# Transformer layer with RWKV and gated delta-rule mixing and gated feed-forward

A Trainium2 kernel in raw Bass, and a series of changes to it. Each change is traced through the code, then its result is given.

The kernel normalises and transposes the input, projects it through `w_in`, and mixes it in `NU` = 16 units of 128 columns. It then applies `w_out` and a gated feed-forward block. Each engine has its own program per block: the sync engine streams weights into `raw`, the scalar and vector engines split them into `hi` and `lo` quanta, and the tensor engine multiplies these into PSUM. While unit u is mixed, the `fill` calls project unit u + 1, and `take_out` copies each finished pass from PSUM to `pu`. Step semaphores, with one count per name and unit, order the engines, and DMA semaphores that rise by 16 count the loads.

## The inputs

The reference program's inputs, by name, type and shape:

~~~text
x: float32 [1, 256, 2048]
norm_mix_pre: float32 [1, 2048]
norm_mix_post: float32 [1, 2048]
norm_ffn_pre: float32 [1, 2048]
norm_ffn_post: float32 [1, 2048]
w_in: float32 [1, 2048, 18912]
rwkv_mix: float32 [1, 6592]
rwkv_w0: float32 [1, 2048]
rwkv_w2: float32 [1, 96, 2048]
rwkv_a0: float32 [1, 2048]
rwkv_a2: float32 [1, 96, 2048]
rwkv_g2: float32 [1, 256, 2048]
rwkv_k_k: float32 [1, 2048]
rwkv_k_a: float32 [1, 2048]
rwkv_r_k: float32 [1, 32, 64]
rwkv_ln_w: float32 [1, 2048]
rwkv_ln_b: float32 [1, 2048]
gdn_conv_w: float32 [1, 4, 6144]
gdn_a_log: float32 [1, 16]
gdn_dt_bias: float32 [1, 16]
gdn_norm_w: float32 [1, 128]
w_out: float32 [1, 2048, 2048]
ffn_w_gate: float32 [1, 2048, 5632]
ffn_w_up: float32 [1, 2048, 5632]
ffn_w_down: float32 [1, 5632, 2048]
~~~

## The kernel

This version passes the check below. Parts that the changes do not touch are left out, as marked.

~~~python
from contextlib import ExitStack
import math
import numpy as np
import concourse.bass as bass
from concourse import mybir
F32 = mybir.dt.float32
F32R = mybir.dt.float32r
I32 = mybir.dt.int32
ALU = mybir.AluOpType
ACT = mybir.ActivationFunctionType
AX = mybir.AxisListType
P = 128
D = 2048
T = 256
NT = T // P
KC = D // P
NU = D // P
CH = 64
RH = 64
FF = 5632
FB = FF // 512
FKC = FF // P
LORA_W, LORA_A, LORA_G = 96, 96, 256
COL_LORA = 3 * D
COL_QKV = 3 * D + LORA_W + LORA_A + LORA_G
COL_Z = COL_QKV + 3 * D
COL_BETA = COL_Z + D
COL_GATE = COL_BETA + 32
NORM_EPS = 1e-6
GN_EPS = 64e-5
KAPPA = math.exp(-0.5)
PW = 384
QU = 24
QL = 16
(MIX_R, MIX_K, MIX_V, W0, A0, K_K, K_A, R_K) = range(8)
TAP = (8, 11, 16, 19)
NORM1, NORM2 = 14, 15
OMM, OKA, HW0, HA0 = 22, 25, 26, 27
NPAR = 28
# ... lines 40 to 47 left out
    def after(self, name, unit=0):
        return unit * self.n + self.names.index(name) + 1
    def step(self, name, ins):
        ins.then_inc(self.sem, self.at(name))
def rsqrt_names(tag):
    return [f"{tag}{i}" for i in range(11)]
def rsqrt(nc, dve, done, tag, unit, y, v, t):
    names = iter(rsqrt_names(tag))
    def step(ins):
        name = next(names)
        done.step(name, ins)
        dve.wait_ge(done.sem, done.after(name, unit))
# ... lines 60 to 65 left out
def build(nc, a, out):
    with ExitStack() as ctx:
        def sb(name, shape, dt=F32, c=ctx):
            return c.enter_context(nc.sbuf_tensor(name, shape, dt))
        def sem(name):
            return ctx.enter_context(nc.semaphore(name))
        ps = ctx.enter_context(nc.psum_tensor("ps", [P, 8, 512], F32))
# ... lines 73 to 88 left out
        mix_ctx = ctx.enter_context(ExitStack())
        def mb(name, shape, dt=F32):
            return sb(name, shape, dt, mix_ctx)
        raw = [mb(f"raw{i}", [P, 8, PW]) for i in range(3)]
        hi = [mb(f"hi{i}", [P, 2, PW], F32R) for i in range(2)]
        lo = [mb(f"lo{i}", [P, 2, PW], F32R) for i in range(2)]
        tlw = mb("tlw", [LORA_W, T])
        tla = mb("tla", [LORA_A, T])
        tlg = mb("tlg", [P, 2, T])
        bg = mb("bg", [P, NT, 2, NU])
        cum_up = mb("cum_up", [P, P])
        strict_up = mb("strict_up", [P, P])
        strict_lo = mb("strict_lo", [P, P])
        m4 = mb("m4", [P, 4, P])
        lev = mb("lev", [P, 7, P])
        ones = mb("ones", [P, 1])
        halves = mb("halves", [P, 1])
        headsel = mb("headsel", [P, 2])
        eps4 = mb("eps4", [P, 4])
        st_scale = mb("st_scale", [P, 6])
        st_eps = mb("st_eps", [P, 6])
        restart = mb("restart", [P, T])
        gnw = mb("gnw", [P, P])
        def columns(j, u):
            if j == 0:
                return [u * P, D + u * P, 2 * D + u * P]
            if j == 1:
                return [COL_QKV + u * P, COL_QKV + D + u * P, COL_QKV + 2 * D + u * P]
            return [COL_Z + u * P, COL_GATE + u * P, COL_GATE + D + u * P]
        def load_unit_weights(sp, u):
            for i in range(6):
                j, half = i // 2, i % 2
                fill = 4 + i
                sp.wait_ge(lo_ready, 24 * u + 4 * fill - 8)
                for seg, col in enumerate(columns(j, u)):
                    sp.dma_start(raw[fill % 3][:, :, seg * P:(seg + 1) * P],
                                 w_in3[:, 8 * half:8 * half + 8, bass.ds(col, P)]
# ... lines 126 to 135 left out
        def split_lo(dve, u, q, w=PW):
# ... lines 137 to 139 left out
            nc.vector.tensor_tensor(lo[q % 2][:, :, 0:w], raw[fill % 3][:, 2 * (q % 4):2 * (q % 4) + 2, 0:w],
                                    hi[q % 2][:, :, 0:w].bitcast(F32), ALU.subtract).then_inc(lo_ready, 1)
        def project(pe, u, q, w=PW):
            base = 0 if u is None else QL + QU * u
            j = q // 8
            if q % 8 == 0:
                if u is not None:
                    pe.wait_ge(pass_out, 3 * u + 2 + (0 if j == 0 else j - 1))
            pe.wait_ge(lo_ready, base + q + 1)
            for k in range(2):
# ... lines 150 to 157 left out
            last.then_inc(quantum_done, 1)
        def pass_columns(u, j):
            return 2 + 3 * u + j + 1
        G8 = range(KC // 2)
# ... lines 162 to 197 left out
        lnb = mb("lnb", [P, P])
        def load_lora(eng, u):
            eng.dma_start(w2s[:], a["rwkv_w2"][0][:, bass.ds(u * P, P)]).then_inc(lora_in, 16)
            eng.dma_start(a2s[:], a["rwkv_a2"][0][:, bass.ds(u * P, P)]).then_inc(lora_in, 16)
        def load_gate(eng, u):
            g2 = a["rwkv_g2"][0].rearrange("(k p) n -> p k n", p=P)
            eng.dma_start(g2s[:], g2[:, :, bass.ds(u * P, P)]).then_inc(gate_in, 16)
        def load_ln(eng, u):
            for dst, src in ((lnw, "rwkv_ln_w"), (lnb, "rwkv_ln_b")):
                eng.dma_start(dst[:], a[src][0][bass.ds(u * P, P)].partition_broadcast(P)).then_inc(ln_in, 16)
        N_SMALL = 21
        with ExitStack() as c1:
            def tb(name, shape, dt=F32):
                return sb(name, shape, dt, c1)
# ... lines 212 to 226 left out
            with nc.Block() as block:
                @block.sync
                def _(sp):
                    sp.dma_start(xt[:], a["x"][0].rearrange("(t p) n -> p t n", p=P)).then_inc(x_in, 16)
                    def rows(v):
                        return v.rearrange("(u p) -> u p", p=P)
                    mix = a["rwkv_mix"][0]
                    vecs = [mix[0:D], mix[D:2 * D], mix[2 * D:3 * D], a["rwkv_w0"][0], a["rwkv_a0"][0],
                            a["rwkv_k_k"][0], a["rwkv_k_a"][0], a["rwkv_r_k"][0].rearrange("h n -> (h n)")]
                    for i, v in enumerate(vecs):
                        sp.dma_start(prow[0][16 * i:16 * i + 16, :], rows(v)).then_inc(small_in, 16)
                    conv = a["gdn_conv_w"][0]
                    for i in range(2):
                        sp.dma_start(prow[1][48 * i:48 * i + 48, :], rows(conv[i])).then_inc(small_in, 16)
                        sp.dma_start(prow[2][48 * i:48 * i + 48, :], rows(conv[2 + i])).then_inc(small_in, 16)
                    sp.dma_start(prow[1][96:112, :], rows(a["norm_mix_pre"][0])).then_inc(small_in, 16)
                    sp.dma_start(prow[1][112:128, :], rows(a["norm_ffn_pre"][0])).then_inc(small_in, 16)
                    with nc.allow_non_contiguous_dma(reason="a few hundred single values"):
                        for i, (c0, n) in enumerate(lora_cols):
                            sp.dma_start(lmix[0:n, i:i + 1],
                                         mix[3 * D + c0:3 * D + c0 + n].rearrange("(p a) -> p a", a=1)
                                         ).then_inc(small_in, 16)
                    sp.dma_start(alog[:], a["gdn_a_log"][0].partition_broadcast(P)).then_inc(small_in, 16)
                    sp.dma_start(dtb[:], a["gdn_dt_bias"][0].partition_broadcast(P)).then_inc(small_in, 16)
                    sp.dma_start(gnw[:], a["gdn_norm_w"][0].partition_broadcast(P)).then_inc(small_in, 16)
                    load_lora(sp, 0)
                    load_gate(sp, 0)
                    load_ln(sp, 0)
                    for fill in range(4):
                        j, half = fill // 2, fill % 2
                        if fill >= 3:
                            sp.wait_ge(lo_ready, 4 * fill - 8)
                        segs = ([(0, COL_LORA, P), (P, COL_LORA + P, P), (2 * P, COL_LORA + 2 * P, P)] if j == 0
                                else [(0, COL_LORA + PW, 64), (64, COL_BETA, 16), (80, COL_BETA + 16, 16)])
                        for at, col, n in segs:
                            sp.dma_start(raw[fill % 3][:, :, at:at + n],
                                         w_in3[:, 8 * half:8 * half + 8, col:col + n]
                                         ).then_inc(weights_in[fill % 3], 16)
                @block.gpsimd
                def _(pool):
                    made = [0]
                    def chain(ins):
                        made[0] += 1
                        ins.then_inc(masks_made, 1)
                        pool.wait_ge(masks_made, made[0])
                    def keep(tile, pattern, base, cm, op=ALU.is_ge, fill=0.0):
                        chain(nc.gpsimd.affine_select(out=tile, in_=tile, compare_op=op, fill=fill, base=base,
                                                      pattern=pattern, channel_multiplier=cm))
                    def chunks(tile):
                        return tile.rearrange("p (b j) -> p b j", j=CH)
                    chain(nc.gpsimd.memset(ident[:], 0.0))
                    keep(ident[:], [[-1, P]], 0, 1, ALU.not_equal, 1.0)
                    for tile, base in ((cum_up, 0), (strict_up, -1)):
                        chain(nc.gpsimd.memset(tile[:], 1.0))
                        keep(chunks(tile[:]), [[CH, 2], [1, CH]], base, -1)
                        keep(chunks(tile[:]), [[-CH, 2], [0, CH]], 0, 1)
                    chain(nc.gpsimd.memset(strict_lo[:], 1.0))
                    keep(chunks(strict_lo[:]), [[-CH, 2], [-1, CH]], -1, 1)
                    keep(chunks(strict_lo[:]), [[CH, 2], [0, CH]], CH - 1, -1)
                    for i in range(6):
                        m = 1 << i
                        nb = P // (2 * m)
                        v = lev[:, i, :].rearrange("p (b e j) -> p b e j", e=2, j=m)
                        chain(nc.gpsimd.memset(lev[:, i, :], 0.0))
                        chain(nc.gpsimd.memset(v[:, :, 0, :], 1.0))
                        keep(v[:, :, 0, :], [[-2 * m, nb], [0, m]], -m, 1)
                        keep(v[:, :, 0, :], [[2 * m, nb], [0, m]], 2 * m - 1, -1)
                    v = lev[:, 6, :].rearrange("p (b e) -> p b e", e=2)
                    chain(nc.gpsimd.memset(lev[:, 6, :], 0.0))
                    keep(v[:, :, 1], [[-2, P // 2]], 0, 1, ALU.not_equal, 1.0)
                    chain(nc.gpsimd.memset(ones[:], 1.0))
                    chain(nc.gpsimd.memset(halves[:], 0.5))
                    chain(nc.gpsimd.memset(headsel[:], 1.0))
                    keep(headsel[:, 0:1], [[0, 1]], RH - 1, -1)
                    keep(headsel[:, 1:2], [[0, 1]], -RH, 1)
                    chain(nc.gpsimd.memset(restart[:], 1.0))
                    chain(nc.gpsimd.memset(restart[:].rearrange("p (c j) -> p c j", j=CH)[:, :, 0:1], 0.0))
                    nc.gpsimd.memset(eps4[:, 0:2], 1e-6)
                    nc.gpsimd.memset(eps4[:, 2:4], 4e-6)
                    nc.gpsimd.memset(st_scale[:, 0:4], 1.0 / RH)
                    nc.gpsimd.memset(st_scale[:, 4:6], 1.0 / P)
                    nc.gpsimd.memset(st_eps[:, 0:4], GN_EPS)
                    nc.gpsimd.memset(st_eps[:, 4:6], NORM_EPS)
                    for i, msk in enumerate((strict_up, cum_up, strict_up, cum_up)):
                        nc.gpsimd.tensor_copy(m4[:, i, :], msk[:])
                @block.scalar
                def _(act):
# ... lines 314 to 321 left out
                    for t in range(NT):
                        A.step(f"xs{t}", nc.scalar.activation(xt[:, t, :], xt[:, t, :], ACT.Copy,
                                                              scale=rx[:, t:t + 1]))
                    act.wait_ge(D_.sem, D_.after("par"))
                    transpose_x_act(act, A, Pe, NORM1)
                    for q in range(QL):
                        split_hi(act, None, q, PW if q < 8 else 96)
                    for j, w in ((0, PW), (1, 96)):
                        act.wait_ge(quantum_done, 8 * (j + 1))
                        for t in range(NT):
                            last = nc.scalar.activation(lp[:, t, PW * j:PW * j + w], ps[:, 4 + 2 * j + t, 0:w],
                                                        ACT.Copy)
                        last.then_inc(pass_out, 1)
                    act.wait_ge(Pe.sem, Pe.after("lora"))
                    act.wait_ge(D_.sem, D_.after("lomm3"))
# ... lines 337 to 343 left out
                    A.step("tlg", nc.scalar.activation(tlg[:], lf[:, 2:4, :], ACT.Tanh, scale=0.5))
                    act.wait_ge(pass_out, 2)
                    A.step("beta", nc.scalar.activation(bg[:, :, 0, :], lp[:, :, 448:464], ACT.Tanh, scale=0.5))
                    A.step("alog", nc.scalar.activation(alog[:], alog[:], ACT.Exp))
# ... lines 348 to 352 left out
                def _(dve):
                    A, D_, Pe = pre_act, pre_dve, pre_pe
                    def step(name, ins):
                        D_.step(name, ins)
                        dve.wait_ge(D_.sem, D_.after(name))
                    dve.wait_ge(A.sem, A.after("ss1"))
                    step("var", nc.vector.tensor_scalar(ss[:], ss[:], 1.0 / D, NORM_EPS, ALU.mult, ALU.add))
                    rsqrt(nc, dve, D_, "rs", 0, rx[:], ss[:], rt[:])
                    dve.wait_ge(Pe.sem, Pe.after("par"))
                    step("par", nc.vector.tensor_copy(par2[:, 0:352], ps[:, 0, 0:352]))
                    transpose_x_dve(dve, D_, A, NORM1)
                    for name, src, dst, num, f0, f1 in (("omm", MIX_R, OMM, 3, -1.0, 1.0), ("oka", K_A, OKA, 1, -1.0, 1.0),
                                                        ("hw0", W0, HW0, 1, 0.5, 0.0), ("ha0", A0, HA0, 1, 0.5, 0.0)):
                        step(name, nc.vector.tensor_scalar(par[:, dst:dst + num, :], par[:, src:src + num, :], f0, f1,
                                                           ALU.mult, ALU.add))
                    dve.wait_ge(small_in, 16 * N_SMALL)
                    for i, (_, n) in enumerate(lora_cols):
                        step(f"lomm{i}", nc.vector.tensor_scalar(lomm[0:n, i:i + 1], lmix[0:n, i:i + 1], -1.0, 1.0,
# ... lines 371 to 393 left out
                def _(pe):
                    A, D_, Pe = pre_act, pre_dve, pre_pe
                    pe.wait_ge(masks_made, 2)
                    pe.wait_ge(small_in, 16 * N_SMALL)
                    for i, nr in enumerate((P, P, 96)):
                        last = nc.tensor.transpose(ps[:, 0, P * i:P * i + nr], prow[i][0:nr, :], ident[0:nr, 0:nr])
                    Pe.step("par", last)
                    pe.wait_ge(D_.sem, D_.after("par"))
                    pe.wait_ge(A.sem, A.after("xs1"))
                    transpose_x_pe(pe, Pe, xt, D_)
                    pe.wait_ge(D_.sem, D_.after("lo7"))
                    for q in range(QL):
                        project(pe, None, q, PW if q < 8 else 96)
                    pe.wait_ge(pass_out, 2)
                    for i, (c0, n) in enumerate(lora_cols):
                        for t in range(NT):
                            last = nc.tensor.transpose(
                                ps[0:n, i // 2, (i % 2) * T + t * P:(i % 2) * T + (t + 1) * P],
                                lp[:, t, c0:c0 + n], ident[:])
                    Pe.step("lora", last)
        with ExitStack() as c2:
# ... lines 415 to 477 left out
            LV = range(5)
            CN = range(T // CH)
# ... lines 480 to 499 left out
            A, V, E, G = (Steps(act_sem, act_names), Steps(dve_sem, dve_names), Steps(pe_sem, pe_names),
                          Steps(pool_sem, pool_names))
            def cols(t):
                return slice(t * P, (t + 1) * P)
            def half(tile, m, odd):
                return tile.rearrange("p a (b e j) -> p a b e j", e=2, j=m)[:, :, :, odd, :]
            def half1(tile, m, odd):
                return tile.rearrange("p (b e j) -> p b e j", e=2, j=m)[:, :, odd, :]
            def mix_pe(pe, u, more):
                q_at = [0]
                def fill(n):
                    if more:
                        for _ in range(n):
                            project(pe, u + 1, q_at[0])
                            q_at[0] += 1
                def after(steps, name):
                    pe.wait_ge(steps.sem, steps.after(name, u))
                def mm(o, l, r, start=True, stop=True):
                    return nc.tensor.matmul(o, l, r, start=start, stop=stop, skip_group_check=True)
                pe.wait_ge(pass_out, pass_columns(u, 2))
                for i in range(3):
                    for t in range(NT):
                        last = nc.tensor.transpose(ps[:, i // 2, (i % 2) * T + t * P:(i % 2) * T + (t + 1) * P],
                                                   pu[:, t, i * P:(i + 1) * P], ident[:])
                E.step("tr1", last)
                for i in range(3):
                    for t in range(NT):
                        last = nc.tensor.transpose(ps[:, 2 + i // 2, (i % 2) * T + t * P:(i % 2) * T + (t + 1) * P],
                                                   pu[:, t, PW + i * P:PW + (i + 1) * P], ident[:])
                E.step("tr2", last)
                fill(3)
                pe.wait_ge(lora_in, 32 * u + 32)
                after(V, "sk")
                mm(ps[:, 0, 0:T], w2s[:], tlw[:])
                E.step("lora", mm(ps[:, 0, T:2 * T], a2s[:], tla[:]))
                fill(3)
                after(V, "silu")
                after(A, "sqq")
                for t in range(NT):
                    o = ps[:, 1, 8 * t:8 * t + 8]
                    mm(o[:, 0:2], sq[:, 0, cols(t)], headsel[:])
                    mm(o[:, 2:3], sq[:, 1, cols(t)], ones[:])
                    mm(o[:, 3:4], sq[:, 2, cols(t)], ones[:])
                    last = mm(o[:, 4:6], prod[:, cols(t)], headsel[:])
                E.step("norms", last)
# ... lines 545 to 646 left out
                E.step("mT", last)
            def take_out(act, u, j, mixing):
                act.wait_ge(quantum_done, QL + QU * u + 8 * (j + 1))
                if mixing is not None:
                    who, name = ((E, "tr1"), (E, "tr2"), (V, "gb"))[j]
                    act.wait_ge(who.sem, who.after(name, mixing))
                for t in range(NT):
                    last = nc.scalar.activation(pu[:, t, j * PW:(j + 1) * PW], ps[:, 4 + 2 * (j % 2) + t, 0:PW],
                                                ACT.Copy)
                last.then_inc(pass_out, 1)
            def mix_act(act, u, more):
                q_at = [0]
                def fill(n):
                    if more:
                        for _ in range(n):
                            split_hi(act, u + 1, q_at[0])
                            if q_at[0] in (9, 17):
                                take_out(act, u + 1, q_at[0] // 8 - 1, u)
                            q_at[0] += 1
                def after(steps, name):
                    act.wait_ge(steps.sem, steps.after(name, u))
                def fn(name, o, i, f=ACT.Copy, **kw):
                    A.step(name, nc.scalar.activation(o, i, f, **kw))
                act.wait_ge(pass_out, pass_columns(u, 2))
                fn("gates", thg, pu[:, :, 2 * PW:3 * PW], ACT.Tanh, scale=0.5)
                fill(3)
# ... lines 673 to 677 left out
                after(E, "tr2")
                for i, x in enumerate("qkv"):
                    fn(f"c{x}", qkv[:, i, :], ps[:, 2 + i // 2, (i % 2) * T:(i % 2 + 1) * T],
                       scale=up[:, TAP[3] + i:TAP[3] + i + 1])
                fill(3)
                after(E, "lora")
                fn("tw", sig[:], ps[:, 0, 0:T], ACT.Tanh, scale=0.5, bias=up[:, HW0:HW0 + 1])
                fn("ta", al[:], ps[:, 0, T:2 * T], ACT.Tanh, scale=0.5, bias=up[:, HA0:HA0 + 1])
                after(V, "kx")
                fn("sqk", sq[:, 0, :], kk[:], ACT.Square)
                fn("tq", th[:].rearrange("p (a b) -> p a b", a=3), qkv[:], ACT.Tanh, scale=0.5)
                after(V, "cex")
                fn("wex", wex[:], wex[:], ACT.Exp, scale=-KAPPA)
                fn("winv", winv[:], cum[:], ACT.Exp, scale=KAPPA)
                fn("winc", winc[:], cum[:], ACT.Exp, scale=-KAPPA)
                after(V, "silu")
                fn("sqq", sq[:, 1:3, :], qkv[:, 0:2, :], ACT.Square)
                fill(4)
                after(E, "rows")
                if more:
                    load_lora(act, u + 1)
                fn("egr", egr[:], ps[:, 3, 0:T], ACT.Exp)
                fn("ege", ege[:].rearrange("p a b -> p (a b)"), ps[:, 3, T:T + 4], ACT.Exp)
                after(V, "dl1")
                fn("edt", dd[:, :, 0, :], dd[:, :, 0, :], ACT.Exp)
                fn("edl", dd[:, :, 1, :], dd[:, :, 1, :], ACT.Exp, scale=-1.0)
                after(V, "rr")
                for h in range(2):
                    hp = slice(RH * h, RH * h + RH)
                    fn(f"ah{h}", arh[hp, h, :, :], ar[hp, :, :])
                fill(1)
                after(E, "tok")
                fn("v", vt[:].rearrange("p a b -> p (a b)"), ps[:, 1, 0:T])
                after(G, "uh")
                for t in range(NT):
                    fn(f"vb{t}", vb[:, t, :], ps[:, 1, T + t * P:T + (t + 1) * P], scale=uh[:, t:t + 1])
                fn("bk", bkt[:].rearrange("p a t b -> p (a t b)"), ps[:, 2, :])
                for t in range(NT):
# ... lines 716 to 719 left out
                for c in CN:
                    t, b = c // 2, c % 2
                    rb = slice(CH * b, CH * b + CH)
                    if c > 0:
                        fill(1)
                    after(E, f"c1_{c}")
                    fn(f"r{c}", rhs[:, 0, :], ps[:, 0, 0:P])
                    after(E, f"c2_{c}")
                    fn(f"un{c}", un[b][rb, :], ps[rb, 2, 0:P], scale=-1.0)
                    after(E, f"c4_{c}")
                    fn(f"y{c}", yy[rb, t, :], ps[rb, 2, P:2 * P])
                    fn(f"o{c}", oo[rb, t, :], ps[rb, 3, P:2 * P])
                fill(3)
                after(V, "yc")
                fn("ysq", sq[:, 0, :], yy[:].rearrange("p a b -> p (a b)"), ACT.Square)
                after(A, "o3")
                fn("osq", sq[:, 1, :], oo[:].rearrange("p a b -> p (a b)"), ACT.Square)
                if more:
                    after(E, "gate")
                    load_gate(act, u + 1)
                after(E, "mT")
                fn("mT", mixT[:, bass.ds(u, 1), :], ps[:, 1:2, 0:T])
                if more:
                    load_ln(act, u + 1)
                    take_out(act, u + 1, 2, u)
            def mix_dve(dve, u, more):
                q_at = [0]
                def fill(n):
                    if more:
                        for _ in range(n):
                            split_lo(dve, u + 1, q_at[0])
                            q_at[0] += 1
                def after(steps, name):
                    dve.wait_ge(steps.sem, steps.after(name, u))
                def done(name):
                    after(V, name)
                def tt(name, o, x, y, op=ALU.mult):
                    V.step(name, nc.vector.tensor_tensor(o, x, y, op))
                def ts(name, o, x, s1, s2, op0, op1=ALU.bypass):
                    if s2 is None:
                        V.step(name, nc.vector.tensor_scalar(o, x, s1, None, op0))
                    else:
                        V.step(name, nc.vector.tensor_scalar(o, x, s1, s2, op0, op1))
# ... lines 763 to 917 left out
                rsqrt(nc, dve, V, "r", u, rs[:], stt[:], rst[:])
                tt("yn", y4, y4, rs[:, 0:4].unsqueeze(2).to_broadcast([P, 4, RH]))
                dve.wait_ge(ln_in, 32 * u + 32)
                done("yn")
                tt("ylw", yy[:], yy[:], lnw[:].unsqueeze(1).to_broadcast([P, NT, P]))
                after(G, "bvb")
                done("ylw")
                tt("ybv", yy[:], yy[:], bv[:], ALU.add)
                after(E, "gate")
                done("ybv")
                tt("yg", yy[:], yy[:], ps[:, 0, 0:T].rearrange("p (a b) -> p a b", a=NT))
                done("yg")
                tt("yga", yy[:], yy[:], ga[:])
                after(G, "ogb")
                done("yga")
                tt("mix", yy[:], yy[:], oo[:], ALU.add)
            def mix_pool(pool, u, more):
                def after(steps, name):
                    pool.wait_ge(steps.sem, steps.after(name, u))
                def tt(name, o, x, y, op=ALU.mult):
                    G.step(name, nc.gpsimd.tensor_tensor(o, x, y, op))
                def clear(name, tile):
                    eye = ident[:].unsqueeze(1).to_broadcast([P, 6, P])
                    tt(name, tile[:], eye, eye, ALU.subtract)
                after(E, "tr1")
                clear("za", yb[0])
                clear("zb", yb[1])
                tt("up", up[:].unsqueeze(2), par[:, :, bass.ds(u, 1)], ones[:].unsqueeze(1).to_broadcast([P, NPAR, 1]))
                for t in range(NT):
                    last = nc.gpsimd.tensor_tensor(ub[:, t, :].unsqueeze(2), bg[:, t, :, bass.ds(u, 1)],
                                                   ones[:].unsqueeze(1).to_broadcast([P, 2, 1]), ALU.mult)
                G.step("ub", last)
                after(G, "ub")
                tt("uh", uh[:], ub[:, :, 0], halves[:].to_broadcast([P, NT]))
                after(A, "edl")
                for t in range(NT):
                    tt(f"dm{t}", dm[:, t, 0:2, :], dd[:, t, 0:1, :].to_broadcast([P, 2, P]), m4[:, 0:2, :])
                tt("dml", dm[:, :, 2, :], dd[:, :, 1, :], strict_lo[:].unsqueeze(1).to_broadcast([P, NT, P]))
                after(A, "v")
                for b in range(2):
                    rb = slice(CH * b, CH * b + CH)
                    after(G, ("dml", "vp0")[b])
                    tt(f"vp{b}", vp[b][rb, :, :], vt[rb, :, :], ones[rb, :].unsqueeze(1).to_broadcast([CH, NT, P]))
                after(G, "vp1")
                after(V, "bon")
                tt("bv", bv[:].rearrange("p t (h j) -> p t h j", h=2), vt[:].rearrange("p t (h j) -> p t h j", h=2),
                   bon[:].unsqueeze(3).to_broadcast([P, NT, 2, RH]))
                pool.wait_ge(ln_in, 32 * u + 32)
                after(G, "bv")
                tt("bvb", bv[:], bv[:], lnb[:].unsqueeze(1).to_broadcast([P, NT, P]), ALU.add)
                after(V, "l1")
                lt1 = lev[:, 6:7, :]
                tt("xtm", xt_[:, 0:4, :], tr[:, :, 0, :], lt1.to_broadcast([P, 4, P]))
                tt("xtg", xt_[:, 4:6, :], tg[:, :, 0, :], lt1.to_broadcast([P, 2, P]))
                after(G, "xtg")
                tt("xti", xt_[:], ident[:].unsqueeze(1).to_broadcast([P, 6, P]), xt_[:], ALU.subtract)
                for i in range(3):
                    after(E, f"X{i}")
                    clear(f"z{i}", yb[i % 2])
                after(V, "r10")
                tt("on", oo[:], oo[:], rs[:, 4:6].unsqueeze(2).to_broadcast([P, NT, P]))
                after(G, "on")
                tt("onw", oo[:], oo[:], gnw[:].unsqueeze(1).to_broadcast([P, NT, P]))
                after(G, "onw")
                tt("ogb", oo[:], oo[:], gb[:])
            with nc.Block() as block:
                @block.sync
                def _(sp):
                    load_unit_weights(sp, 0)
                    with sp.Fori(1, NU) as u:
                        load_unit_weights(sp, u)
                @block.gpsimd
                def _(pool):
                    for tile in (arh, vp[0], vp[1], un[0], un[1], vn[0], vn[1], st):
                        nc.gpsimd.memset(tile[:], 0.0)
                    with pool.Fori(0, NU - 1) as u:
                        mix_pool(pool, u, True)
                    mix_pool(pool, NU - 1, False)
                @block.scalar
                def _(act):
                    for q in range(QU):
                        split_hi(act, 0, q)
                        if q in (9, 17):
                            take_out(act, 0, q // 8 - 1, None)
                    take_out(act, 0, 2, None)
                    with act.Fori(0, NU - 1) as u:
                        mix_act(act, u, True)
                    mix_act(act, NU - 1, False)
                @block.vector
                def _(dve):
                    for q in range(QU):
                        split_lo(dve, 0, q)
                    with dve.Fori(0, NU - 1) as u:
                        mix_dve(dve, u, True)
                    mix_dve(dve, NU - 1, False)
                @block.tensor
                def _(pe):
                    for q in range(QU):
                        project(pe, 0, q)
                    with pe.Fori(0, NU - 1) as u:
                        mix_pe(pe, u, True)
                    mix_pe(pe, NU - 1, False)
        mix_ctx.close()
        CB = 512
        NB = D // CB
# ... lines 1023 to 1035 left out
        def stage_hi(act, s, n, src):
            if not (isinstance(n, int) and n < 2):
                act.wait_ge(s.used, n - 1)
            nc.scalar.activation(whi[s.par][:], src, ACT.Copy).then_inc(s.hi, 1)
            s.par ^= 1
        def stage_lo(dve, s, n, src):
            dve.wait_ge(s.hi, n + 1)
            nc.vector.tensor_tensor(wlo[s.par][:], src, whi[s.par][:].bitcast(F32), ALU.subtract).then_inc(s.lo, 1)
            s.par ^= 1
        def stage_mm(pe, s, n, left_hi, left_lo, o, first, last):
# ... lines 1046 to 1084 left out
        with ExitStack() as c3:
# ... lines 1086 to 1088 left out
            S = Stream("out")
            x1_in, row_in = sem("x1_in"), sem("row_in")
            A = Steps(sem("out_act"), ["xh"] + post_act + ["ss0", "ss1", "xs0", "xs1"] + [f"hi{g}" for g in G8])
            V = Steps(sem("out_dve"), ["xl"] + post_dve + ["v2"] + rsqrt_names("q") + [f"lo{g}" for g in G8])
            E = Steps(sem("out_pe"), [f"x{g}" for g in G8])
            w3 = a["w_out"][0].rearrange("(kc p) n -> p kc n", p=P)
            QB = KC // 2
            def quantum(q):
                return wr[:, (q // 2) % 4, 2 * (q % 2):2 * (q % 2) + 2, :]
            with nc.Block() as block:
                @block.sync
                def _(sp):
                    def load(b, i):
                        sp.dma_start(wr[:, i, :, :], w3[:, 4 * i:4 * i + 4, bass.ds(b * CB, CB)]
                                     ).then_inc(S.landed[i], 16)
                    for i in range(4):
                        load(0, i)
                    sp.dma_start(x1[:], a["x"][0].rearrange("(t p) n -> p t n", p=P)).then_inc(x1_in, 16)
                    sp.dma_start(row[:], a["norm_mix_post"][0].partition_broadcast(P)).then_inc(row_in, 16)
                    with sp.Fori(1, NB) as b:
                        for i in range(4):
                            sp.wait_ge(S.lo, b * QB + 2 * i + 2 - QB)
                            load(b, i)
                @block.scalar
                def _(act):
                    S.par = 0
                    A.step("xh", nc.scalar.activation(xh[:], keep[:], ACT.Copy))
                    def block_hi(b):
                        for q in range(QB):
                            if q % 2 == 0:
                                act.wait_ge(S.landed[q // 2], b * 16 + 16)
                            stage_hi(act, S, b * QB + q, quantum(q))
                    block_hi(0)
                    with act.Fori(1, NB) as b:
                        block_hi(b)
                    post_norm_act(act, A, junk[:, 0:CB], S.used, NB * QB)
                    for t in range(NT):
                        act.wait_ge(V.sem, V.after(f"a{t}"))
                        if t:
                            act.wait_ge(A.sem, A.after("ss0"))
                        A.step(f"ss{t}", nc.scalar.activation(junk[:], x2[:, t, :], ACT.Square,
                                                              accum_out=ssx[:, t:t + 1]))
                    act.wait_ge(V.sem, V.after("q10"))
                    for t in range(NT):
                        A.step(f"xs{t}", nc.scalar.activation(y1[:, t, :], x2[:, t, :], ACT.Copy,
                                                              scale=rr[:, t:t + 1]))
                    transpose_x_act(act, A, E, NORM2)
                @block.vector
                def _(dve):
                    S.par = 0
                    dve.wait_ge(A.sem, A.after("xh"))
                    V.step("xl", nc.vector.tensor_tensor(xl[:], keep[:], xh[:].bitcast(F32), ALU.subtract))
                    def block_lo(b):
                        for q in range(QB):
                            stage_lo(dve, S, b * QB + q, quantum(q))
                    with dve.Fori(0, NB) as b:
                        block_lo(b)
                    dve.wait_ge(x1_in, 16)
                    dve.wait_ge(row_in, 16)
                    post_norm_dve(dve, A, V, y1[:], x1[:], x2)
                    dve.wait_ge(A.sem, A.after("ss1"))
                    V.step("v2", nc.vector.tensor_scalar(ssx[:], ssx[:], 1.0 / D, NORM_EPS, ALU.mult, ALU.add))
                    dve.wait_ge(V.sem, V.after("v2"))
                    rsqrt(nc, dve, V, "q", 0, rr[:], ssx[:], rtm[:])
                    transpose_x_dve(dve, V, A, NORM2)
                @block.tensor
                def _(pe):
                    S.par = 0
                    pe.wait_ge(V.sem, V.after("xl"))
                    with pe.Fori(0, NB) as b:
                        for q in range(QB):
                            stage_mm(pe, S, b * QB + q, xh[:, 2 * q:2 * q + 2, :], xl[:, 2 * q:2 * q + 2, :],
                                     lambda t: ps[:, bass.ds(b * NT + t, 1), :], q == 0, q == QB - 1)
                    pe.wait_ge(A.sem, A.after("xs1"))
                    transpose_x_pe(pe, E, y1, V)
# ... lines 1164 to 1170 left out
        S = Stream("ffn")
# ... lines 1172 to 1176 left out
        A = Steps(sem("ffn_act"), post_act)
        V = Steps(sem("ffn_dve"), post_dve)
# ... lines 1179 to 1181 left out
        QF = 2 * (KC // 2)
        QD = QF * FB
        JD = FKC // 2
        def quantum(q):
            return wr[:, (q // 2) % 4, 2 * (q % 2):2 * (q % 2) + 2, :]
        def down_quantum(s, b):
            return wr[:, 2 * s:2 * s + 2, :, :].rearrange("p k a c -> p k (a c)")[:, :, b * CB:(b + 1) * CB]
        with nc.Block() as block:
            @block.sync
            def _(sp):
                def load(jb, f, first):
                    if not (first and f < 4):
                        sp.wait_ge(S.lo, jb * QF + 2 * f - 6)
                    w = wg if f < 4 else wu
                    kc = 4 * (f % 4)
                    sp.dma_start(wr[:, f % 4, :, :], w[:, kc:kc + 4, bass.ds(jb * CB, CB)]
                                 ).then_inc(S.landed[f % 4], 16)
                for f in range(8):
                    load(0, f, True)
                sp.dma_start(row[:], a["norm_ffn_post"][0].partition_broadcast(P)).then_inc(row2_in, 16)
                with sp.Fori(1, FB) as jb:
                    for f in range(8):
                        load(jb, f, False)
                def load_down(j, s, split):
                    sp.wait_ge(S.lo, split)
                    src = wd[j] if isinstance(j, int) else wd[bass.ds(j, 1)].rearrange("o p k n -> p (o k) n")
                    sp.dma_start(wr[:, 2 * s:2 * s + 2, :, :].rearrange("p k a c -> p k (a c)"), src
                                 ).then_inc(down_in[s], 16)
                load_down(0, 0, QD - 4)
                load_down(1, 1, QD)
                with sp.Fori(1, JD // 2) as jj:
                    for s in range(2):
                        load_down(jj * 2 + s, s, jj * (2 * NB) + (QD + (s + 1) * NB - 2 * NB))
                sp.wait_ge(V.sem, V.after("a1"))
                sp.dma_start(out[0].rearrange("(t p) n -> p t n", p=P), y2[:]).then_inc(result_out, 16)
                sp.wait_ge(result_out, 16)
            @block.scalar
            def _(act):
                S.par = 0
                def store(jb):
                    act.wait_ge(turned, jb + 1)
                    nc.scalar.activation(hidT[:, bass.ds(jb * 4, 4), :],
                                         ps[:, 4:6, :].rearrange("p a (k c) -> p (a k) c", c=T), ACT.Copy
                                         ).then_inc(stored, 1)
                def block_act(jb, first):
                    for q in range(QF):
                        if q % 2 == 0:
                            act.wait_ge(S.landed[(q // 2) % 4], jb * 32 + 16 * (q // 8 + 1))
                        stage_hi(act, S, jb * QF + q, quantum(q))
                        if q == 3 and not first:
                            store(jb - 1)
                        if q == 9:
                            act.wait_ge(S.used, jb * QF + QF // 2)
                            nc.scalar.activation(tg_[:], ps[:, 0:2, :], ACT.Tanh, scale=0.5).then_inc(tanh_done, 1)
                block_act(0, True)
                with act.Fori(1, FB) as jb:
                    block_act(jb, False)
                store(FB - 1)
                def down_act(j, s, n, landed):
                    if not isinstance(j, int):
                        act.wait_ge(S.used, n - NB)
                    nc.scalar.activation(hh[s][:], hidT[:, bass.ds(j * 2, 2), :], ACT.Copy).then_inc(left_hi, 1)
                    act.wait_ge(down_in[s], landed)
                    for b in range(NB):
                        stage_hi(act, S, n + b, down_quantum(s, b))
                act.wait_ge(stored, FB)
                for s in range(2):
                    down_act(s, s, QD + NB * s, 16)
                with act.Fori(1, JD // 2) as jj:
                    for s in range(2):
                        down_act(jj * 2 + s, s, jj * (2 * NB) + (QD + NB * s), jj * 16 + 16)
                post_norm_act(act, A, tg_[:, 0, :], S.used, QD + NB * JD)
            @block.vector
            def _(dve):
# ... lines 1256 to 1277 left out
                def down_dve(j, s, n):
                    dve.wait_ge(left_hi, j + 1)
                    nc.vector.tensor_tensor(hl[s][:], hidT[:, bass.ds(j * 2, 2), :], hh[s][:].bitcast(F32),
                                            ALU.subtract).then_inc(left_lo, 1)
                    for b in range(NB):
                        stage_lo(dve, S, n + b, down_quantum(s, b))
# ... lines 1284 to 1327 left out
_INS = ["x", "norm_mix_pre", "norm_mix_post", "norm_ffn_pre", "norm_ffn_post", "w_in", "rwkv_mix", "rwkv_w0",
        "rwkv_w2", "rwkv_a0", "rwkv_a2", "rwkv_g2", "rwkv_k_k", "rwkv_k_a", "rwkv_r_k", "rwkv_ln_w", "rwkv_ln_b",
        "gdn_conv_w", "gdn_a_log", "gdn_dt_bias", "gdn_norm_w", "w_out", "ffn_w_gate", "ffn_w_up", "ffn_w_down"]
def kernel(**inputs):
# ... lines 1332 to 1335 left out
    for name in _INS:
        v = np.ascontiguousarray(inputs[name])
        arrays[f"in_{name}"] = v
        aps[name] = nc.dram_tensor(f"in_{name}", v.shape, mybir.dt.from_np(v.dtype), kind="ExternalInput").ap()
    out = nc.dram_tensor("out_x", (1, T, D), F32, kind="ExternalOutput").ap()
# ... lines 1341 to 1344 left out
~~~

## The check

Each version is built for the chip and then run in the instruction-level simulator with its race detector on. The run must end, and the outputs must be finite and agree with the reference within bounds. A version can fail by a data race (a PSUM bank conflict among them), a semaphore race, a deadlock, NaN or inf, wrong values, a read of memory that it has not written, or a refusal by the build. The simulator fills memory that was never written with NaN and refuses most reads of bytes that still belong to an earlier tile.

## Change 1, to the kernel above

This one passes the check and is taken as given; later changes start from it.

~~~diff
--- before.py
+++ after.py
@@ -957,7 +957,7 @@
                 for b in range(2):
                     rb = slice(CH * b, CH * b + CH)
                     after(G, ("dml", "vp0")[b])
-                    tt(f"vp{b}", vp[b][rb, :, :], vt[rb, :, :], ones[rb, :].unsqueeze(1).to_broadcast([CH, NT, P]))
+                    G.step(f"vp{b}", nc.gpsimd.tensor_copy(vp[b][rb, :, :], vt[rb, :, :]))
                 after(G, "vp1")
                 after(V, "bon")
                 tt("bv", bv[:].rearrange("p t (h j) -> p t h j", h=2), vt[:].rearrange("p t (h j) -> p t h j", h=2),
~~~

## Change 2, on top of change 1

~~~diff
--- before.py
+++ after.py
@@ -102,7 +102,6 @@
         m4 = mb("m4", [P, 4, P])
         lev = mb("lev", [P, 7, P])
         ones = mb("ones", [P, 1])
-        halves = mb("halves", [P, 1])
         headsel = mb("headsel", [P, 2])
         eps4 = mb("eps4", [P, 4])
         st_scale = mb("st_scale", [P, 6])
@@ -264,6 +263,9 @@
                                          ).then_inc(weights_in[fill % 3], 16)
                 @block.gpsimd
                 def _(pool):
+                    load_lora(pool, 0)
+                    load_gate(pool, 0)
+                    load_ln(pool, 0)
                     made = [0]
                     def chain(ins):
                         made[0] += 1
@@ -295,7 +297,6 @@
                     chain(nc.gpsimd.memset(lev[:, 6, :], 0.0))
                     keep(v[:, :, 1], [[-2, P // 2]], 0, 1, ALU.not_equal, 1.0)
                     chain(nc.gpsimd.memset(ones[:], 1.0))
-                    chain(nc.gpsimd.memset(halves[:], 0.5))
                     chain(nc.gpsimd.memset(headsel[:], 1.0))
                     keep(headsel[:, 0:1], [[0, 1]], RH - 1, -1)
                     keep(headsel[:, 1:2], [[0, 1]], -RH, 1)
@@ -516,12 +517,14 @@
                     pe.wait_ge(steps.sem, steps.after(name, u))
                 def mm(o, l, r, start=True, stop=True):
                     return nc.tensor.matmul(o, l, r, start=start, stop=stop, skip_group_check=True)
-                pe.wait_ge(pass_out, pass_columns(u, 2))
+                pe.wait_ge(A.sem, u * A.n)
+                pe.wait_ge(pass_out, pass_columns(u, 0))
                 for i in range(3):
                     for t in range(NT):
                         last = nc.tensor.transpose(ps[:, i // 2, (i % 2) * T + t * P:(i % 2) * T + (t + 1) * P],
                                                    pu[:, t, i * P:(i + 1) * P], ident[:])
                 E.step("tr1", last)
+                pe.wait_ge(pass_out, pass_columns(u, 1))
                 for i in range(3):
                     for t in range(NT):
                         last = nc.tensor.transpose(ps[:, 2 + i // 2, (i % 2) * T + t * P:(i % 2) * T + (t + 1) * P],
@@ -694,8 +697,6 @@
                 fn("sqq", sq[:, 1:3, :], qkv[:, 0:2, :], ACT.Square)
                 fill(4)
                 after(E, "rows")
-                if more:
-                    load_lora(act, u + 1)
                 fn("egr", egr[:], ps[:, 3, 0:T], ACT.Exp)
                 fn("ege", ege[:].rearrange("p a b -> p (a b)"), ps[:, 3, T:T + 4], ACT.Exp)
                 after(V, "dl1")
@@ -735,13 +736,9 @@
                 after(A, "o3")
                 fn("osq", sq[:, 1, :], oo[:].rearrange("p a b -> p (a b)"), ACT.Square)
                 if more:
-                    after(E, "gate")
-                    load_gate(act, u + 1)
+                    take_out(act, u + 1, 2, u)
                 after(E, "mT")
                 fn("mT", mixT[:, bass.ds(u, 1), :], ps[:, 1:2, 0:T])
-                if more:
-                    load_ln(act, u + 1)
-                    take_out(act, u + 1, 2, u)
             def mix_dve(dve, u, more):
                 q_at = [0]
                 def fill(n):
@@ -934,21 +931,21 @@
             def mix_pool(pool, u, more):
                 def after(steps, name):
                     pool.wait_ge(steps.sem, steps.after(name, u))
+                    pool.wait_ge(masks_made, 2)
                 def tt(name, o, x, y, op=ALU.mult):
                     G.step(name, nc.gpsimd.tensor_tensor(o, x, y, op))
-                def clear(name, tile):
-                    eye = ident[:].unsqueeze(1).to_broadcast([P, 6, P])
-                    tt(name, tile[:], eye, eye, ALU.subtract)
                 after(E, "tr1")
-                clear("za", yb[0])
-                clear("zb", yb[1])
-                tt("up", up[:].unsqueeze(2), par[:, :, bass.ds(u, 1)], ones[:].unsqueeze(1).to_broadcast([P, NPAR, 1]))
+                G.step("za", nc.gpsimd.memset(yb[0][:], 0.0))
+                G.step("zb", nc.gpsimd.memset(yb[1][:], 0.0))
+                G.step("up", nc.gpsimd.tensor_copy(up[:].unsqueeze(2), par[:, :, bass.ds(u, 1)]))
                 for t in range(NT):
-                    last = nc.gpsimd.tensor_tensor(ub[:, t, :].unsqueeze(2), bg[:, t, :, bass.ds(u, 1)],
-                                                   ones[:].unsqueeze(1).to_broadcast([P, 2, 1]), ALU.mult)
+                    last = nc.gpsimd.tensor_copy(ub[:, t, :].unsqueeze(2), bg[:, t, :, bass.ds(u, 1)])
                 G.step("ub", last)
                 after(G, "ub")
-                tt("uh", uh[:], ub[:, :, 0], halves[:].to_broadcast([P, NT]))
+                G.step("uh", nc.gpsimd.tensor_scalar(uh[:].unsqueeze(2), ub[:, :, 0:1], 0.5, None, ALU.mult))
+                if more:
+                    after(E, "norms")
+                    load_lora(pool, u + 1)
                 after(A, "edl")
                 for t in range(NT):
                     tt(f"dm{t}", dm[:, t, 0:2, :], dd[:, t, 0:1, :].to_broadcast([P, 2, P]), m4[:, 0:2, :])
@@ -956,9 +953,7 @@
                 after(A, "v")
                 for b in range(2):
                     rb = slice(CH * b, CH * b + CH)
-                    after(G, ("dml", "vp0")[b])
                     G.step(f"vp{b}", nc.gpsimd.tensor_copy(vp[b][rb, :, :], vt[rb, :, :]))
-                after(G, "vp1")
                 after(V, "bon")
                 tt("bv", bv[:].rearrange("p t (h j) -> p t h j", h=2), vt[:].rearrange("p t (h j) -> p t h j", h=2),
                    bon[:].unsqueeze(3).to_broadcast([P, NT, 2, RH]))
@@ -973,13 +968,19 @@
                 tt("xti", xt_[:], ident[:].unsqueeze(1).to_broadcast([P, 6, P]), xt_[:], ALU.subtract)
                 for i in range(3):
                     after(E, f"X{i}")
-                    clear(f"z{i}", yb[i % 2])
+                    G.step(f"z{i}", nc.gpsimd.memset(yb[i % 2][:], 0.0))
+                if more:
+                    after(E, "gate")
+                    load_gate(pool, u + 1)
                 after(V, "r10")
                 tt("on", oo[:], oo[:], rs[:, 4:6].unsqueeze(2).to_broadcast([P, NT, P]))
                 after(G, "on")
                 tt("onw", oo[:], oo[:], gnw[:].unsqueeze(1).to_broadcast([P, NT, P]))
                 after(G, "onw")
                 tt("ogb", oo[:], oo[:], gb[:])
+                if more:
+                    after(V, "ybv")
+                    load_ln(pool, u + 1)
             with nc.Block() as block:
                 @block.sync
                 def _(sp):
~~~

The change issues unit loads from the pool queue, replaces pool arithmetic with memsets and copies, drops the waits around `vp0` and `vp1`, splits the tensor engine's `pass_out` wait, and moves `take_out` before `mT`. Two things are to be checked: whether `vp0`, `vp1` and `bv` need no wait between them, and whether each threshold on `lora_in`, `gate_in` and `ln_in` implies its unit's loads have landed.

`vp0` covers partitions 0 to 63, `vp1` covers 64 to 127, and `dml` and `bv` cover all 128. They write four different tiles, so no value passes between them. The Q7 cores take 16 partitions each, counted from an instruction's first partition. Core 0 therefore reads 64 to 79 in `vp1`, and core 4 reads them in `dml` and `bv`. Without the waits `vp1` can read there while `dml` still does, which can corrupt data, so the waits ahead of `vp1` were needed.

The setup block runs earlier. There `load_lora(sp, 0)` stays while `load_lora(pool, 0)` is added. Each writes `w2s` and `a2s`, adds 32 to `lora_in`, and waits on no count of it. The Trainium skill (DMA: Bandwidth & Descriptors) states that a waited completion semaphore is the ordering available between DMAs, so the two writes of `w2s` race. The count breaks too: unit 0 brings `lora_in` to 64, which is unit 1's threshold `32 * u + 32`. `gate_in` and `ln_in` double likewise. The `vp` hazard lies in the later block, so `w2s` is met first.

Verdict: it fails with a data race.

Result: the version failed with a data race.

~~~text
RaceCondition: Single-core race (core 0)
WRITE(w2s) without proper synchronization with prior op WRITE(w2s) that updates lora_in to 16, but this WRITE only waited on lora_in >= 0. Both are SDMA packets (numbered per (queue, engine) ring, over the whole run, in the order their producers registered them): prior is packets on SWDGE queue 0 (qPoolDynamic) engines 0,1,2,3,4,5,6,7,8,9,10,11,12,13,14,15 (#0 on engine 0); current is packets on HWDGE queue of SP (qSPDynamicHW) engines 0,1,2,3,4,5,6,7,8,9,10,11,12,13,14,15 (#22 on engine 0): different DMA queues, and nothing but a waited semaphore orders packets across queues. Remedy: wait the [cut]
[cut]
~~~

## Change 3, on top of change 1

~~~diff
--- before.py
+++ after.py
@@ -102,7 +102,6 @@
         m4 = mb("m4", [P, 4, P])
         lev = mb("lev", [P, 7, P])
         ones = mb("ones", [P, 1])
-        halves = mb("halves", [P, 1])
         headsel = mb("headsel", [P, 2])
         eps4 = mb("eps4", [P, 4])
         st_scale = mb("st_scale", [P, 6])
@@ -249,9 +248,6 @@
                     sp.dma_start(alog[:], a["gdn_a_log"][0].partition_broadcast(P)).then_inc(small_in, 16)
                     sp.dma_start(dtb[:], a["gdn_dt_bias"][0].partition_broadcast(P)).then_inc(small_in, 16)
                     sp.dma_start(gnw[:], a["gdn_norm_w"][0].partition_broadcast(P)).then_inc(small_in, 16)
-                    load_lora(sp, 0)
-                    load_gate(sp, 0)
-                    load_ln(sp, 0)
                     for fill in range(4):
                         j, half = fill // 2, fill % 2
                         if fill >= 3:
@@ -264,6 +260,9 @@
                                          ).then_inc(weights_in[fill % 3], 16)
                 @block.gpsimd
                 def _(pool):
+                    load_lora(pool, 0)
+                    load_gate(pool, 0)
+                    load_ln(pool, 0)
                     made = [0]
                     def chain(ins):
                         made[0] += 1
@@ -295,7 +294,6 @@
                     chain(nc.gpsimd.memset(lev[:, 6, :], 0.0))
                     keep(v[:, :, 1], [[-2, P // 2]], 0, 1, ALU.not_equal, 1.0)
                     chain(nc.gpsimd.memset(ones[:], 1.0))
-                    chain(nc.gpsimd.memset(halves[:], 0.5))
                     chain(nc.gpsimd.memset(headsel[:], 1.0))
                     keep(headsel[:, 0:1], [[0, 1]], RH - 1, -1)
                     keep(headsel[:, 1:2], [[0, 1]], -RH, 1)
@@ -516,12 +514,14 @@
                     pe.wait_ge(steps.sem, steps.after(name, u))
                 def mm(o, l, r, start=True, stop=True):
                     return nc.tensor.matmul(o, l, r, start=start, stop=stop, skip_group_check=True)
-                pe.wait_ge(pass_out, pass_columns(u, 2))
+                pe.wait_ge(A.sem, u * A.n)
+                pe.wait_ge(pass_out, pass_columns(u, 0))
                 for i in range(3):
                     for t in range(NT):
                         last = nc.tensor.transpose(ps[:, i // 2, (i % 2) * T + t * P:(i % 2) * T + (t + 1) * P],
                                                    pu[:, t, i * P:(i + 1) * P], ident[:])
                 E.step("tr1", last)
+                pe.wait_ge(pass_out, pass_columns(u, 1))
                 for i in range(3):
                     for t in range(NT):
                         last = nc.tensor.transpose(ps[:, 2 + i // 2, (i % 2) * T + t * P:(i % 2) * T + (t + 1) * P],
@@ -934,21 +934,21 @@
             def mix_pool(pool, u, more):
                 def after(steps, name):
                     pool.wait_ge(steps.sem, steps.after(name, u))
+                    pool.wait_ge(masks_made, 2)
                 def tt(name, o, x, y, op=ALU.mult):
                     G.step(name, nc.gpsimd.tensor_tensor(o, x, y, op))
-                def clear(name, tile):
-                    eye = ident[:].unsqueeze(1).to_broadcast([P, 6, P])
-                    tt(name, tile[:], eye, eye, ALU.subtract)
                 after(E, "tr1")
-                clear("za", yb[0])
-                clear("zb", yb[1])
-                tt("up", up[:].unsqueeze(2), par[:, :, bass.ds(u, 1)], ones[:].unsqueeze(1).to_broadcast([P, NPAR, 1]))
+                G.step("za", nc.gpsimd.memset(yb[0][:], 0.0))
+                G.step("zb", nc.gpsimd.memset(yb[1][:], 0.0))
+                G.step("up", nc.gpsimd.tensor_copy(up[:].unsqueeze(2), par[:, :, bass.ds(u, 1)]))
                 for t in range(NT):
-                    last = nc.gpsimd.tensor_tensor(ub[:, t, :].unsqueeze(2), bg[:, t, :, bass.ds(u, 1)],
-                                                   ones[:].unsqueeze(1).to_broadcast([P, 2, 1]), ALU.mult)
+                    last = nc.gpsimd.tensor_copy(ub[:, t, :].unsqueeze(2), bg[:, t, :, bass.ds(u, 1)])
                 G.step("ub", last)
                 after(G, "ub")
-                tt("uh", uh[:], ub[:, :, 0], halves[:].to_broadcast([P, NT]))
+                G.step("uh", nc.gpsimd.tensor_scalar(uh[:].unsqueeze(2), ub[:, :, 0:1], 0.5, None, ALU.mult))
+                if more:
+                    after(E, "norms")
+                    load_lora(pool, u + 1)
                 after(A, "edl")
                 for t in range(NT):
                     tt(f"dm{t}", dm[:, t, 0:2, :], dd[:, t, 0:1, :].to_broadcast([P, 2, P]), m4[:, 0:2, :])
@@ -973,13 +973,19 @@
                 tt("xti", xt_[:], ident[:].unsqueeze(1).to_broadcast([P, 6, P]), xt_[:], ALU.subtract)
                 for i in range(3):
                     after(E, f"X{i}")
-                    clear(f"z{i}", yb[i % 2])
+                    G.step(f"z{i}", nc.gpsimd.memset(yb[i % 2][:], 0.0))
+                if more:
+                    after(E, "gate")
+                    load_gate(pool, u + 1)
                 after(V, "r10")
                 tt("on", oo[:], oo[:], rs[:, 4:6].unsqueeze(2).to_broadcast([P, NT, P]))
                 after(G, "on")
                 tt("onw", oo[:], oo[:], gnw[:].unsqueeze(1).to_broadcast([P, NT, P]))
                 after(G, "onw")
                 tt("ogb", oo[:], oo[:], gb[:])
+                if more:
+                    after(V, "ybv")
+                    load_ln(pool, u + 1)
             with nc.Block() as block:
                 @block.sync
                 def _(sp):
~~~

The change issues unit loads from the pool queue, replaces pool arithmetic with memsets, copies and a `tensor_scalar`, and splits the tensor engine's `pass_out` wait between the two transpose groups. Two things are to be checked: whether every write to `w2s`, `a2s`, `g2s`, `lnw` and `lnb` is ordered and counted as their readers' waits assume, and whether `tr1` overwrites PSUM only after the previous unit's reads.

`load_lora` issues two DMAs, so unit 0's loads, now on the pool queue alone, bring `lora_in` to 32. In unit 0 the pool passes `after(E, "norms")` and issues `load_lora(pool, u + 1)`, which is worth another 32. The scalar engine keeps its own `load_lora(act, u + 1)` behind `after(E, "rows")`. That is a tensor-engine step; the tensor engine itself waited for `lora_in` 32 only, so it proves nothing of the pool's new transfers.

Two queues therefore write `w2s` with no wait between them, and this is a data race. Both carry the same columns, but the counts harm a chip: 64, unit 1's threshold, can come from two `w2s` transfers without `a2s`, and the total of 96 meets unit 2's threshold before unit 2 is loaded. `load_gate` and `load_ln` are doubled too, later in the unit.

`tr1` writes banks 0 and 1. `pe.wait_ge(A.sem, u * A.n)` needs all scalar steps of earlier units, including `mT`, which reads `ps[:, 1:2, 0:T]`. The scalar reads there are ordered; the doubled loads are not.

Verdict: it fails with a data race.

Result: the version failed with a data race.

~~~text
RaceCondition: Single-core race (core 0)
WRITE(w2s) without proper synchronization with prior op WRITE(w2s) that updates lora_in to 48, but this WRITE only waited on lora_in >= 32. Both are SDMA packets (numbered per (queue, engine) ring, over the whole run, in the order their producers registered them): prior is packets on SWDGE queue 0 (qPoolDynamic) engines 0,1,2,3,4,5,6,7,8,9,10,11,12,13,14,15 (#5 on engine 0); current is packets on HWDGE queue of Activation (qActDynamicHW) engines 0,1,2,3,4,5,6,7,8,9,10,11,12,13,14,15 (#0 on engine 0): different DMA queues, and nothing but a waited semaphore orders packets across queues. Remedy: [cut]
[cut]
~~~

## Change 4, on top of change 1

~~~diff
--- before.py
+++ after.py
@@ -102,7 +102,6 @@
         m4 = mb("m4", [P, 4, P])
         lev = mb("lev", [P, 7, P])
         ones = mb("ones", [P, 1])
-        halves = mb("halves", [P, 1])
         headsel = mb("headsel", [P, 2])
         eps4 = mb("eps4", [P, 4])
         st_scale = mb("st_scale", [P, 6])
@@ -249,9 +248,6 @@
                     sp.dma_start(alog[:], a["gdn_a_log"][0].partition_broadcast(P)).then_inc(small_in, 16)
                     sp.dma_start(dtb[:], a["gdn_dt_bias"][0].partition_broadcast(P)).then_inc(small_in, 16)
                     sp.dma_start(gnw[:], a["gdn_norm_w"][0].partition_broadcast(P)).then_inc(small_in, 16)
-                    load_lora(sp, 0)
-                    load_gate(sp, 0)
-                    load_ln(sp, 0)
                     for fill in range(4):
                         j, half = fill // 2, fill % 2
                         if fill >= 3:
@@ -264,6 +260,9 @@
                                          ).then_inc(weights_in[fill % 3], 16)
                 @block.gpsimd
                 def _(pool):
+                    load_lora(pool, 0)
+                    load_gate(pool, 0)
+                    load_ln(pool, 0)
                     made = [0]
                     def chain(ins):
                         made[0] += 1
@@ -295,7 +294,6 @@
                     chain(nc.gpsimd.memset(lev[:, 6, :], 0.0))
                     keep(v[:, :, 1], [[-2, P // 2]], 0, 1, ALU.not_equal, 1.0)
                     chain(nc.gpsimd.memset(ones[:], 1.0))
-                    chain(nc.gpsimd.memset(halves[:], 0.5))
                     chain(nc.gpsimd.memset(headsel[:], 1.0))
                     keep(headsel[:, 0:1], [[0, 1]], RH - 1, -1)
                     keep(headsel[:, 1:2], [[0, 1]], -RH, 1)
@@ -516,7 +514,8 @@
                     pe.wait_ge(steps.sem, steps.after(name, u))
                 def mm(o, l, r, start=True, stop=True):
                     return nc.tensor.matmul(o, l, r, start=start, stop=stop, skip_group_check=True)
-                pe.wait_ge(pass_out, pass_columns(u, 2))
+                pe.wait_ge(A.sem, u * A.n)
+                pe.wait_ge(pass_out, pass_columns(u, 0))
                 for i in range(3):
                     for t in range(NT):
                         last = nc.tensor.transpose(ps[:, i // 2, (i % 2) * T + t * P:(i % 2) * T + (t + 1) * P],
@@ -694,8 +693,6 @@
                 fn("sqq", sq[:, 1:3, :], qkv[:, 0:2, :], ACT.Square)
                 fill(4)
                 after(E, "rows")
-                if more:
-                    load_lora(act, u + 1)
                 fn("egr", egr[:], ps[:, 3, 0:T], ACT.Exp)
                 fn("ege", ege[:].rearrange("p a b -> p (a b)"), ps[:, 3, T:T + 4], ACT.Exp)
                 after(V, "dl1")
@@ -735,13 +732,9 @@
                 after(A, "o3")
                 fn("osq", sq[:, 1, :], oo[:].rearrange("p a b -> p (a b)"), ACT.Square)
                 if more:
-                    after(E, "gate")
-                    load_gate(act, u + 1)
+                    take_out(act, u + 1, 2, u)
                 after(E, "mT")
                 fn("mT", mixT[:, bass.ds(u, 1), :], ps[:, 1:2, 0:T])
-                if more:
-                    load_ln(act, u + 1)
-                    take_out(act, u + 1, 2, u)
             def mix_dve(dve, u, more):
                 q_at = [0]
                 def fill(n):
@@ -934,21 +927,21 @@
             def mix_pool(pool, u, more):
                 def after(steps, name):
                     pool.wait_ge(steps.sem, steps.after(name, u))
+                    pool.wait_ge(masks_made, 2)
                 def tt(name, o, x, y, op=ALU.mult):
                     G.step(name, nc.gpsimd.tensor_tensor(o, x, y, op))
-                def clear(name, tile):
-                    eye = ident[:].unsqueeze(1).to_broadcast([P, 6, P])
-                    tt(name, tile[:], eye, eye, ALU.subtract)
                 after(E, "tr1")
-                clear("za", yb[0])
-                clear("zb", yb[1])
-                tt("up", up[:].unsqueeze(2), par[:, :, bass.ds(u, 1)], ones[:].unsqueeze(1).to_broadcast([P, NPAR, 1]))
+                G.step("za", nc.gpsimd.memset(yb[0][:], 0.0))
+                G.step("zb", nc.gpsimd.memset(yb[1][:], 0.0))
+                G.step("up", nc.gpsimd.tensor_copy(up[:].unsqueeze(2), par[:, :, bass.ds(u, 1)]))
                 for t in range(NT):
-                    last = nc.gpsimd.tensor_tensor(ub[:, t, :].unsqueeze(2), bg[:, t, :, bass.ds(u, 1)],
-                                                   ones[:].unsqueeze(1).to_broadcast([P, 2, 1]), ALU.mult)
+                    last = nc.gpsimd.tensor_copy(ub[:, t, :].unsqueeze(2), bg[:, t, :, bass.ds(u, 1)])
                 G.step("ub", last)
                 after(G, "ub")
-                tt("uh", uh[:], ub[:, :, 0], halves[:].to_broadcast([P, NT]))
+                G.step("uh", nc.gpsimd.tensor_scalar(uh[:].unsqueeze(2), ub[:, :, 0:1], 0.5, None, ALU.mult))
+                if more:
+                    after(E, "norms")
+                    load_lora(pool, u + 1)
                 after(A, "edl")
                 for t in range(NT):
                     tt(f"dm{t}", dm[:, t, 0:2, :], dd[:, t, 0:1, :].to_broadcast([P, 2, P]), m4[:, 0:2, :])
@@ -973,13 +966,19 @@
                 tt("xti", xt_[:], ident[:].unsqueeze(1).to_broadcast([P, 6, P]), xt_[:], ALU.subtract)
                 for i in range(3):
                     after(E, f"X{i}")
-                    clear(f"z{i}", yb[i % 2])
+                    G.step(f"z{i}", nc.gpsimd.memset(yb[i % 2][:], 0.0))
+                if more:
+                    after(E, "gate")
+                    load_gate(pool, u + 1)
                 after(V, "r10")
                 tt("on", oo[:], oo[:], rs[:, 4:6].unsqueeze(2).to_broadcast([P, NT, P]))
                 after(G, "on")
                 tt("onw", oo[:], oo[:], gnw[:].unsqueeze(1).to_broadcast([P, NT, P]))
                 after(G, "onw")
                 tt("ogb", oo[:], oo[:], gb[:])
+                if more:
+                    after(V, "ybv")
+                    load_ln(pool, u + 1)
             with nc.Block() as block:
                 @block.sync
                 def _(sp):
~~~

The change moves unit loads to the pool queue, replaces pool arithmetic with memsets and copies, moves the last `take_out` before `mT`, and starts the transposes on `pass_columns(u, 0)` and a wait on `A.sem`. Two things are to be checked: whether the `pu` columns that `tr2` reads are written before it, and whether `load_lora`, `load_gate` and `load_ln` overwrite their buffers only after the last reads.

`tr2` reads `pu` columns from `PW` to `2 * PW`, written by `take_out` with `j` 1, while `pass_columns(u, 0)` = 3u + 3 vouches for `j` 0 alone. For u of 1 and above, `pe.wait_ge(A.sem, u * A.n)` needs every scalar step of unit u - 1. Its `mT` stands behind all `fill` calls in a strict FIFO queue, hence behind that `take_out`. In unit 0 the `take_out` at `q` 17 precedes `split_hi(act, 0, 18)`. `project(pe, 0, 18)` waits for `lo_ready` 16 + 18 + 1 = 35, a quantum that subtracts `hi`. The columns are written first in every unit.

The matmuls of step `lora` read `w2s` and `a2s`; `load_lora` waits for the later `norms`. The Trainium skill (TensorE: Matmul & The Clock Gate) states that matmuls complete in program order. `load_gate` keeps `after(E, "gate")`. `ybv` follows `done("ylw")`, the `lnw` read, and `after(G, "bvb")`, the `lnb` read; `load_ln` waits for `ybv`. Each unit is loaded once, adding 32 to `lora_in` and `ln_in`, as `32 * u + 32` expects.

Verdict: it passes the check.

Result: the version passed the check.
